# A change to a kernel

A Trainium2 kernel in raw Bass. Each change is traced through the code before it is run; then its result is given, and at the end why.

## The inputs

From the reference program:

~~~python
D_MODEL = 2048
BATCH = 1
SEQ = 512
DEPTH = 1
DEC_BATCH = 8
DEC_SEQ = 1
PAST_LEN = 2048
PAGE_SIZE = 128
HEAD_DIM = 128
N_HEADS_A = 8
N_HEADS_B = 8
DK_B = 128
DV_B = 128
WIDTH_A = N_HEADS_A * HEAD_DIM
WIDTH_B = N_HEADS_B * DV_B
MIX_WIDTH = WIDTH_A + WIDTH_B
DILATIONS = ((128, 1), (512, 4), (2048, 16))
MAX_WINDOW = 2048
ROPE_THETA = 500000.0
ROPE_DIM = HEAD_DIM // 4
CONV_WIDTH = 4
CONV_CH = 2 * N_HEADS_B * DK_B + N_HEADS_B * DV_B
CHUNK = 64
EPS = 1e-6
IN_COLS = 4 * WIDTH_A + CONV_CH + WIDTH_B + 2 * N_HEADS_B
kernel_name = 'hybrid_dilated_swa_gated_deltanet_step'
_drawn_inputs = setup_inputs
def setup_inputs(seed: int = 0) -> dict:
    key = jax.random.key(seed)
    ks = jax.random.split(key, 14)
    win_buf = min(MAX_WINDOW, PAST_LEN)
    f32 = jnp.float32
    dt = jnp.exp(jax.random.uniform(ks[10], (DEPTH, N_HEADS_B), f32, math.log(1e-3), math.log(1e-1)))
    return {
        'x_prompt': jax.random.normal(ks[0], (BATCH, SEQ, D_MODEL), f32),
        'x_sample': jax.random.normal(ks[1], (DEC_BATCH, DEC_SEQ, D_MODEL), f32),
        'cache_win_k': jax.random.normal(ks[2], (DEPTH, DEC_BATCH, win_buf, N_HEADS_A, HEAD_DIM), f32),
        'cache_win_v': jax.random.normal(ks[3], (DEPTH, DEC_BATCH, win_buf, N_HEADS_A, HEAD_DIM), f32),
        'state_conv': jax.random.normal(ks[4], (DEPTH, DEC_BATCH, CONV_WIDTH - 1, CONV_CH), f32),
        'state_delta': 0.1 * jax.random.normal(ks[5], (DEPTH, DEC_BATCH, N_HEADS_B, DK_B, DV_B), f32),
        'g_pre': 1.0 + 0.02 * jax.random.normal(ks[6], (DEPTH, D_MODEL), f32),
        'w_in': jax.random.normal(ks[7], (DEPTH, D_MODEL, IN_COLS), f32) * D_MODEL ** -0.5,
        'conv_w': jax.random.normal(ks[8], (DEPTH, CONV_WIDTH, CONV_CH), f32) * CONV_WIDTH ** -0.5,
        'a_log': jnp.log(jax.random.uniform(ks[9], (DEPTH, N_HEADS_B), f32, 1.0, 16.0)),
        'dt_bias': dt + jnp.log(-jnp.expm1(-dt)),
        'onorm_w': 1.0 + 0.02 * jax.random.normal(ks[11], (DEPTH, DV_B), f32),
        'w_out': jax.random.normal(ks[12], (DEPTH, MIX_WIDTH, D_MODEL), f32) * MIX_WIDTH ** -0.5,
        'g_post': 1.0 + 0.02 * jax.random.normal(ks[13], (DEPTH, D_MODEL), f32),
    }
def setup_inputs(seed=0):
    import zlib
    import numpy as np
    out = dict(_drawn_inputs(seed))
    spreads = {}
    factors = {}
    for name, (base, spread) in spreads.items():
        noise = np.random.default_rng([zlib.crc32(name.encode()), seed]).standard_normal(out[name].shape)
        drawn = base * np.exp(spread * noise) if base else spread * noise
        out[name] = jnp.asarray(drawn.astype(out[name].dtype))
    for name, factor in factors.items():
        out[name] = (out[name] * factor).astype(out[name].dtype)
    return out
~~~

## The kernel

This version passes the check below. Parts that the changes do not touch are left out, as marked.

~~~python
from contextlib import ExitStack
import numpy as np
import concourse.bass as bass
from concourse import mybir
F32 = mybir.dt.float32
F32R = mybir.dt.float32r
ALU = mybir.AluOpType
ACT = mybir.ActivationFunctionType
AX = mybir.AxisListType
P = 128
D = 2048
TP = 512
NB = 8
TT = TP + NB
# ... lines 15 to 17 left out
NH = 8
HD = 128
NC = TP // P
# ... lines 21 to 26 left out
SCALE = HD ** -0.5
LEVELS = 7
# ... lines 29 to 31 left out
def tables():
# ... lines 33 to 41 left out
    kk = np.arange(TP)
# ... lines 43 to 56 left out
class Chain:
    def __init__(self, eng, sem):
        self.eng, self.sem, self.base, self.off, self.n, self.per = eng, sem, 0, 0, 0, 0
    def at(self, h, first, per):
        self.off, self.n, self.per = (h - first) * per, 0, per
    def end(self, iterations):
        assert iterations == 1 or self.n == self.per, (self.n, self.per)
        self.base, self.off, self.n = self.base + iterations * self.n, 0, 0
    def link(self, ins):
        self.n += 1
        ins.then_inc(self.sem, 1)
        self.eng.wait_ge(self.sem, self.off + (self.base + self.n))
# ... lines 69 to 71 left out
def build(nc, x_prompt, x_sample, cache_k, cache_v, state_conv, state_delta, g_pre, w_in, conv_w, a_log, dt_bias,
# ... lines 73 to 79 left out
    with ExitStack() as ctx:
# ... lines 81 to 91 left out
        ident = sb("ident", [P, P])
        upper = sb("upper", [P, P])
        ones = sb("ones", [P, P])
        levels = sb("levels", [P, LEVELS, P], mybir.dt.bfloat16)
        arena = sb("arena", [P, 4096 + 2 * TT])
# ... lines 97 to 102 left out
        b_kb, b_kbT, b_kdec, b_vb, b_D, b_QK, b_U, b_T, b_Y, b_B0 = [
            arena[:, n * TP:(n + 1) * TP].rearrange("p (c d) -> p c d", c=NC) for n in range(10)]
        b_A = b_kb
        b_B = (b_B0, b_D)
        b_o = b_T
        xq = sb("xq", [P, 3 + TT])
        xk = sb("xk", [P, TT])
        xv = sb("xv", [P, TT])
        xz = sb("xz", [P, TT])
        cq = sb("cq", [P, TT])
        acc = sb("acc", [P, TT])
        ez = sb("ez", [P, TT])
        sz = sb("sz", [P, TT])
        small = sb("small", [P, 4 * P])
        S = small[:, 0:P]
# ... lines 118 to 142 left out
        sk = sb("sk", [P, 4, NC])
        oq = sb("oq", [P, NC])
        on = sb("on", [P, 2, NC])
# ... lines 146 to 160 left out
        s_in = xz[:, 0:P]
        xba = cq[0:16, :]
# ... lines 163 to 165 left out
        xres = [arena[:, 0:D], arena[:, D:2 * D]]
        qb = sb("qb", [P, WA])
        K_TILE, V_TILE = (kv[:, 0], kv[:, 1], kv[:, 0]), (kv[:, 1], kv[:, 0], qb[:])
# ... lines 169 to 184 stand in the diff
        s = {n: sem(n) for n in NAMES.split()}
        raw_in = [sem(f"w_raw_in{q}") for q in range(NQ)]
        def lo_sem(q):
# ... lines 188 to 190 left out
        def _(sp):
# ... lines 192 to 198 left out
            sp.dma_start(ident[:], c_ident).then_inc(s["c_in"], 16)
# ... lines 200 to 211 left out
            sp.dma_start(cv_s[0, :, 0:2, :], state_conv[0, :, 1:3, :]).then_inc(s["S_out"], 16)
# ... lines 213 to 311 left out
        def _(pe):
# ... lines 313 to 404 left out
            def tail_a(h):
                yield
                pe.wait_ge(s["probs_ok"], 4 * h + 4)
                for kt in range(NC):
# ... lines 409 to 413 left out
                    if kt != 2:
                        last.then_inc(s["probT_ps"], 1)
                        yield
                for kt in range(NC):
                    if kt < 3:
                        pe.wait_ge(s["probT_ok"], 3 * h + kt + 1)
# ... lines 420 to 424 left out
                last.then_inc(s["attn_ps"], 1)
            def own_b(h):
                for j in range(3):
                    yield from idle(10 if j == 0 else 8)
                    pe.wait_ge(s["proj_sb"], 8 * h + (2 * T_B + 2 * (j + 1)))
                    if j == 0 and (not isinstance(h, int) or h > 0):
                        pe.wait_ge(s["d_add"], 2 * h)
                        pe.wait_ge(s["crow_ok"], 3 * h)
                    elif j > 0:
                        pe.wait_ge(s["crow_ok"], 3 * h + j)
                    pe.transpose(MD[0:11, 1, 0:P], xq[:, 3 + TP - 3:3 + TT], ident[:]).then_inc(s["crow_ps"], 1)
            def mix_b(h):
                chunks = range(NC)
                yield
                pe.wait_ge(s["q_silu"], h + 1)
                pe.wait_ge(s["kv_silu"], 2 * h + 2)
# ... lines 441 to 455 stand in the diff
                yield from idle(2)
                pe.wait_ge(s["mix_tok"], 3 * h + 3)
                for c in chunks:
                    last = pe.transpose(mx(0)[:, c, :], b_kb[:, c, :], ident[:])
# ... lines 460 to 462 left out
                for c in chunks:
                    last = pe.matmul(mx(1)[:, c, :], xk[:, c * P:(c + 1) * P], b_kbT[:, c, :], start=True, stop=True)
                last.then_inc(s["mix_kk"], 1)
                for c in chunks:
                    last = pe.matmul(mx(2)[:, c, :], xk[:, c * P:(c + 1) * P], cq[:, c * P:(c + 1) * P], start=True,
# ... lines 468 to 471 left out
                for c in chunks:
                    last = pe.transpose(mx(0)[:, c, :], b_U[:, c, :], ident[:])
                last.then_inc(s["mix_T_ps"], 1)
                for n in range(1, LEVELS):
                    yield
                    pe.wait_ge(s["mix_B"], LEVELS * h + n + 1)
                    if n == 1:
                        pe.wait_ge(s["mix_T"], h + 1)
                        pe.wait_ge(s["mix_A"], h + 1)
# ... lines 481 to 498 stand in the diff
                        yield
                        pe.wait_ge(s["ch_S"], NC * h + c)
                        pe.matmul(MX[:, 0, 0:P], b_kbT[:, c, :], S, start=True, stop=True).then_inc(s["ch_kS"], 1)
                        if c > 1:
                            pe.wait_ge(s["ch_o1"], (NC - 1) * h + c - 1)
                        pe.matmul(MX[:, 1, 0:P], cq[:, c * P:(c + 1) * P], S, start=True, stop=True).then_inc(
                            s["ch_o_ps"], 1)
                    yield
                    if c == 0:
                        pe.wait_ge(s["mix_UT"], (2 * LEVELS - 3) * h + 2 * LEVELS - 3)
                    pe.wait_ge(s["ch_r"], NC * h + c + 1)
                    pe.matmul(MX[:, 2, 0:P], b_U[:, c, :], rr, start=True, stop=True).then_inc(s["ch_v_ps"], 1)
# ... lines 511 to 517 left out
                pe.wait_ge(s["o_n"], h + 1)
                for c in chunks:
                    last = pe.transpose(mx(0)[:, c, :], b_o[:, c, :], ident[:])
                last.then_inc(s["o_T"], 1)
            def new_scores():
                pe.wait_ge(s["qkp"], 1)
# ... lines 524 to 526 left out
                last.then_inc(s["snew_ps"], 1)
                yield
            def delta_decode(h):
# ... lines 530 to 532 left out
                pe.wait_ge(s["crow_ok"], 3 * h + 3)
# ... lines 534 to 608 left out
            for c in range(NC + 1):
                n = P if c < NC else NB
                last = pe.matmul(MD[0:n, 0, c:c + 1], acc[:, c * P:c * P + n], ones[:, 0:1], start=True, stop=True)
            last.then_inc(s["ss_y"], 1)
            pe.wait_ge(s["proj_sb"], 2 * (T_O + KT))
            for c in range(NC + 1):
                n = P if c < NC else NB
                for b in range(4):
                    if c > 0:
                        pe.wait_ge(s["y_out_ok"], 4 * (c - 1) + b + 1)
                    for k in range(4):
                        last = pe.transpose(MX[0:n, b, k * P:(k + 1) * P], gated[:, 4 * b + k, c * P:c * P + n],
                                            ident[:])
                    last.then_inc(s["y_T"], 1)
        @block.scalar
        def _(act):
            ch = Chain(act, s["act_chain"])
            def hi(T, par, q, n=P, first=False):
# ... lines 627 to 631 left out
                        act.wait_ge(s["proj_ps"], 2 * T - 2)
                act.activation(w_hi[:, par, 4 * q:4 * q + 4, 0:n], w_raw[:, q, :, 0:n], ACT.Copy).then_inc(
                    s["w_hi_ok"], 1)
# ... lines 635 to 640 stand in the diff
                n = dst.shape[0]
                act.activation(dst[:, o:o + HALF], PJ[0:n, half, 0:HALF], ACT.Copy).then_inc(s["proj_sb"], 1)
            def head(T, dsts, before, work, guards, first_split=False):
# ... lines 644 to 656 left out
            A_DST = [(xq[:], 0), (xk[:], 0), (xv[:], 0), (xz[:], 0)]
            B_DST = [(xq[:], 3), (xq[:], 3), (xq[:], 3), (xz[:], 0)]
            def guards_a(h):
                def guard(j):
                    if isinstance(h, int) and h == 0:
                        return
                    if j == 0:
                        act.wait_ge(s["scores"], 4 * h)
                        act.wait_ge(s["stash_q"], h)
                        act.wait_ge(s["stash_k"], h)
                    if j == 2:
                        act.wait_ge(s["stash_v"], h)
                    if j == 3:
                        act.wait_ge(s["z_ok"], h)
                return guard
            def guards_b(h):
                def guard(j):
                    if isinstance(h, int) and h == 0 and j == 0:
                        act.wait_ge(s["scores"], 4 * NH)
                        act.wait_ge(s["stash_q"], NH)
                        act.wait_ge(s["zero_cols"], 1)
                    elif j == 0:
                        act.wait_ge(s["conv_ok"], 3 * h)
                        act.wait_ge(s["crow_ps"], 3 * h)
                    if j in (1, 2):
                        act.wait_ge(s["conv_ok"], 3 * h + j)
                        act.wait_ge(s["crow_ps"], 3 * h + j)
                    if j == 3:
                        if isinstance(h, int) and h == 0:
                            act.wait_ge(s["z_ok"], NH)
# ... lines 687 to 692 stand in the diff
                if c == 0:
                    act.wait_ge(s["x_in"], 16 * (NC + 1))
                    act.wait_ge(s["ssum_set"], 1)
                if c > 0:
                    act.wait_ge(s["x_sq"], c)
                act.activation(junk[0:n], src, ACT.Square, accum_out=ssum[0:n, c:c + 1]).then_inc(s["x_sq"], 1)
            act.wait_ge(s["x_sq"], NC + 1)
            rsqrt(rstd[:], ssum[:], 1.0 / D, s["rstd_ok"])
            act.wait_ge(s["vec_ps"], 1)
            act.activation(vecT[:], MD[:, 0, 0:33], ACT.Copy).then_inc(s["vec_sb"], 1)
            for m in range(2):
                act.wait_ge(s["st_ps"], 12 * m + 12)
                act.activation(stT[:, 12 * m:12 * m + 12, :].rearrange("p m w -> p (m w)"), MX[:, 2 + m, 0:336],
                               ACT.Copy).then_inc(s["st_sb"], 1)
            act.wait_ge(s["vec_sb"], 1)
            act.wait_ge(s["x_sq"], NC + 1)
            for k in range(KT):
                act.wait_ge(s["hT_ps"], KT + k + 1)
                act.activation(h_hi[:, k, 0:TP], MX[:, k % 4, :], ACT.Copy, scale=vecT[:, k:k + 1]).then_inc(
# ... lines 712 to 715 left out
            def gates():
                yield from idle(8)
                act.wait_ge(s["gates_pe"], 1)
                act.activation(gt[:, 0:NC].rearrange("p c a h -> p (c a h)"), MD[:, 0, 0:64], ACT.Copy)
                act.activation(gt[0:NB, NC].rearrange("p a h -> p (a h)"), MD[0:NB, 0, 64:80], ACT.Copy).then_inc(
# ... lines 721 to 727 left out
                act.activation(gneg[:], adt[:, 0], ACT.Exp).then_inc(s["gates_act"], 1)
# ... lines 729 to 742 left out
            def own_a(h):
# ... lines 744 to 746 left out
                if not first:
                    act.wait_ge(s["k_out"], 16 * h)
                    act.wait_ge(s["row_out"], 16 * h)
                    act.wait_ge(s["qrow_out"], 16 * h)
                act.activation(ktok, mx(2), ACT.Copy).then_inc(s["ktok_ok"], 1)
                act.activation(qkrow.rearrange("p a d -> p (a d)"), MX[0:NB, 3, 0:2 * P], ACT.Copy).then_inc(
# ... lines 753 to 755 left out
                act.dma_start(kp_v[:, :, h, :], ktok).then_inc(s["k_out"], 16)
# ... lines 757 to 760 left out
                if not first:
                    act.wait_ge(s["v_out"], 32 * h)
                    act.wait_ge(s["attn_ps"], h)
                act.activation(vtok, mx(2), ACT.Copy).then_inc(s["vtok_ok"], 1)
                act.activation(vrow, MX[0:NB, 3, 0:P], ACT.Copy).then_inc(s["vtok_ok"], 1)
                yield
                act.wait_ge(s["vtok_ok"], 2 * h + 2)
                act.dma_start(vp_v[:, :, h, :], vtok).then_inc(s["v_out"], 16)
                act.dma_start(wv_s[0, :, 0, h, :], vrow).then_inc(s["v_out"], 16)
                yield from idle(3)
                act.wait_ge(s["negmax"], h + 1)
                for i in range(NC):
                    p = probs[:, i * (i + 1) // 2 * P:(i + 1) * (i + 2) // 2 * P]
                    act.activation(p, p, ACT.Exp, bias=stat[:, 0, i:i + 1], accum_out=stat[:, 1, i:i + 1]).then_inc(
                        s["expd"], 1)
            def tail_a(h):
# ... lines 777 to 783 stand in the diff
                        s["probT_ok"], 1)
                    yield
            def own_b(h):
                for j, m in enumerate((1, 2, 0)):
                    yield from idle(10 if j == 0 else 7)
                    act.wait_ge(s["crow_ps"], 3 * h + j + 1)
                    if j > 0 or not isinstance(h, int) or h > 0:
                        act.wait_ge(s["crow_out"], 32 * (3 * h + j))
                    act.activation(rows, MD[0:11, 1, 0:P], ACT.Copy).then_inc(s["crow_ok"], 1)
                    yield
                    act.wait_ge(s["conv_ok"], 3 * h + j + 1)
                    if j == 0:
                        act.wait_ge(s["z_ok"], NH)
                        if not isinstance(h, int) or h > 0:
# ... lines 798 to 816 stand in the diff
                yield
                act.wait_ge(s["mix_kbT_ps"], h + 1)
                act.activation(b_kbT, mx(0), ACT.Copy).then_inc(s["mix_kbT"], 1)
                yield from idle(3)
                act.wait_ge(s["mix_T_ps"], h + 1)
                act.activation(b_T, mx(0), ACT.Copy).then_inc(s["mix_T"], 1)
# ... lines 823 to 829 stand in the diff
                        yield
                        act.wait_ge(s["ch_o_ps"], (2 * NC - 1) * h + 2 * c)
                        act.wait_ge(s["o_sq"], NC * h + c)
                        act.activation(o1, MX[:, 1, 0:P], ACT.Copy, scale=oq[:, c:c + 1]).then_inc(s["ch_o1"], 1)
                    yield
                    act.wait_ge(s["ch_v_ps"], NC * h + c + 1)
                    act.activation(vn, MX[:, 2, 0:P], ACT.Copy).then_inc(s["ch_v"], 1)
                    yield
                    act.wait_ge(s["ch_o"], NC * h + c + 1)
                    act.activation(o1, b_o[:, c, :], ACT.Square, accum_out=on[:, 0, c:c + 1]).then_inc(
                        s["o_sq"], 1)
                act.wait_ge(s["o_sq"], NC * h + NC)
                rsqrt(on[:, 1, :], on[:, 0, :], 1.0 / HD, s["on_rs"])
            def delta_decode(h):
                yield from idle(2)
                act.wait_ge(s["d_sum"], h + 1)
                rsqrt(dd[:, 9:11, :], MD[:, 1, 0:2 * NB].rearrange("p (a b) -> p a b", a=2), 1.0, s["d_rs"])
                yield from idle(3)
                act.wait_ge(s["d_rows"], h + 1)
                rsqrt(dd[:, 10, :], MD[:, 1, 2 * P:2 * P + NB], 1.0 / HD, s["d_rs2"])
                act.activation(kvr.rearrange("p a d -> p (a d)"), MD[0:NB, 1, 0:2 * P], ACT.Copy).then_inc(
                    s["d_rows_ok"], 1)
            def attn_decode(b):
                yield from idle(16)
                act.wait_ge(s["sc_max"], b + 1)
                act.activation(pd.rearrange("p a t -> p (a t)"), MD[0:NH, 0, 0:3 * P], ACT.Exp, bias=ds[:, 1:2],
                               scale=SCALE, accum_out=ds[:, 3:4])
                act.activation(ds[:, 4:5], ds[:, 2:3], ACT.Exp).then_inc(s["p_exp"], 1)
                yield from idle(2)
                act.wait_ge(s["p_T"], b + 1)
                act.activation(pT[:].rearrange("p a h -> p (a h)"), MD[:, 0, 0:4 * NH], ACT.Copy).then_inc(
                    s["pT_ok"], 1)
            for seg in range(SEGS):
                if seg % 2 == 0:
                    hi(1, 1, seg // 2, first=True)
                if seg == 4:
# ... lines 866 to 877 stand in the diff
            copy_out(T_O - 1, 1, xz[:])
            work = [mix_b(NH - 1), delta_decode(NH - 1), attn_decode(NH - 1)]
            for n in range(40):
                for g in work:
                    next(g, None)
            act.wait_ge(s["gated_a"], NH)
            act.wait_ge(s["gated_ad"], NB)
            act.wait_ge(s["gated_b"], NH)
            act.wait_ge(s["gated_bd"], NH)
            for k in range(KT):
                act.activation(h_hi[:, k, :], gated[:, k, :], ACT.Copy).then_inc(s["g_hi"], 1)
# ... lines 889 to 898 left out
            ch.end(1)
            act.wait_ge(s["fin_rs"], 1)
            rsqrt(fin[:], fin[:], 1.0 / D, s["fin_rs"])
        @block.vector
        def _(dve):
            ch = Chain(dve, s["dve_chain"])
            link = ch.link
            def lo(T, par, q, n=P):
                dve.wait_ge(s["w_hi_ok"], 4 * T + q + 1)
                dve.tensor_tensor(w_lo[:, par, 4 * q:4 * q + 4, 0:n], w_raw[:, q, :, 0:n],
                                  w_hi[:, par, 4 * q:4 * q + 4, 0:n].bitcast(F32), ALU.subtract).then_inc(
# ... lines 910 to 944 left out
            def gates():
# ... lines 946 to 970 left out
                dve.tensor_tensor(G6[:, 4], tot, G6[:, 1], ALU.subtract).then_inc(s["gates_dve"], 1)
# ... lines 972 to 974 left out
            def rope_on(x, ps_ready, n, ok):
# ... lines 976 to 980 left out
                dve.tensor_tensor(x[0:ROT, 0:TT], t1, t2, ALU.add).then_inc(ok, 1)
            def own_a(h):
# ... lines 983 to 986 left out
                rope_on(xk, s["k_rot"], h + 1, s["k_ok"])
                yield from idle(9)
                for i in range(NC):
# ... lines 990 to 992 left out
                    dve.wait_ge(s["scores"], NC * h + i + 1)
                    if i == 0 and not first:
                        dve.wait_ge(s["probT_ps"], 3 * h)
                    link(dve.scalar_tensor_tensor(p, MX[:, i, 0:(i + 1) * P], SCALE, lnmask[:, (NC - 1 - i) * P:TP],
                                                  ALU.mult, ALU.add))
                    link(dve.tensor_reduce(stat[:, 0, i:i + 1], p, AX.X, ALU.max))
                dve.tensor_scalar(stat[:, 0, :], stat[:, 0, :], -1.0, None, ALU.mult).then_inc(s["negmax"], 1)
                yield
                yield
                dve.wait_ge(s["expd"], NC * h + NC)
                link(dve.reciprocal(stat[:, 2, :], stat[:, 1, :]))
                for i in range(NC):
                    p = probs[:, i * (i + 1) // 2 * P:(i + 1) * (i + 2) // 2 * P]
# ... lines 1006 to 1014 stand in the diff
                dve.wait_ge(s["z_ok"], h + 1)
                dve.wait_ge(s["attn_ps"], h + 1)
                dve.tensor_tensor(gated[:, h, 0:TP], MX[:, 3, :], sz[:, 0:TP], ALU.mult).then_inc(s["gated_a"], 1)
            def own_b(h):
                first = isinstance(h, int) and h == 0
                for j, m in enumerate((1, 2, 0)):
                    yield from idle(9 if j == 0 else 6)
                    dve.wait_ge(s["proj_sb"], 8 * h + (2 * T_B + 2 * (j + 1)))
                    if j == 0:
                        dve.wait_ge(s["cw_ok"], h + 1)
                        if not first:
                            dve.wait_ge(s["q_silu"], h)
                    else:
                        dve.wait_ge(s["kv_silu"], 2 * h + j)
                    w = cw[:, m, :]
                    link(dve.tensor_scalar(acc[:, 0:TP], xq[:, 0:TP], w[:, 24:25], None, ALU.mult))
                    for i in range(1, CW):
                        link(dve.scalar_tensor_tensor(acc[:, 0:TP], xq[:, i:i + TP], w[:, 24 + i:25 + i],
                                                      acc[:, 0:TP], ALU.mult, ALU.add))
                    st = w[:, 0:24].rearrange("p (b i) -> p b i", i=3)
                    link(dve.tensor_scalar(acc[:, TP:TT], st[:, :, 0], w[:, 24:25], None, ALU.mult))
                    for i in range(1, CW):
                        src = st[:, :, i] if i < 3 else xq[:, 3 + TP:3 + TT]
                        ins = dve.scalar_tensor_tensor(acc[:, TP:TT], src, w[:, 24 + i:25 + i], acc[:, TP:TT],
                                                       ALU.mult, ALU.add)
                        if i < 3:
# ... lines 1041 to 1075 stand in the diff
                dve.tensor_tensor(sk[:, 3, :], sk[:, 0, :], hg[:, 4, :], ALU.mult).then_inc(s["mix_scal"], 1)
                dve.tensor_tensor(sk[:, 2, :], sk[:, 0, :], hg[:, 0, :], ALU.mult).then_inc(s["mix_scal"], 1)
# ... lines 1078 to 1084 stand in the diff
                dve.wait_ge(s["mix_gb"], h + 1)
                link(dve.tensor_tensor(b_D, mx(3), bc(hg[:, 1, :]), ALU.subtract))
                dve.tensor_scalar(b_D, b_D, 0.0, None, ALU.min).then_inc(s["mix_arg"], 1)
                yield
                dve.wait_ge(s["mix_D"], h + 1)
                dve.wait_ge(s["mix_W"], h + 1)
                link(dve.tensor_tensor(b_D, b_D, b_QK, ALU.mult))
# ... lines 1092 to 1097 stand in the diff
                for n in range(1, LEVELS):
                    yield
                    yield
                    z = (2 * LEVELS - 3) * h + 2 * (n - 1) + 1
# ... lines 1102 to 1110 stand in the diff
                    else:
                        yield
                        dve.wait_ge(s["ch_kS"], (NC - 1) * h + c)
                        dve.scalar_tensor_tensor(rr, MX[:, 0, 0:P], hg[:, 2, c:c + 1], b_vb[:, c, :], ALU.mult,
                                                 ALU.add).then_inc(s["ch_r"], 1)
# ... lines 1116 to 1118 left out
                    if c == 0:
                        dve.wait_ge(s["S_out"], 16 * h + 16)
                        dve.tensor_copy(S, MX[:, 0, 0:P]).then_inc(s["ch_S"], 1)
                    else:
                        dve.scalar_tensor_tensor(S, S, hg[:, 5, c:c + 1], MX[:, 0, 0:P], ALU.mult,
                                                 ALU.add).then_inc(s["ch_S"], 1)
                    dve.wait_ge(s["ch_o_ps"], (2 * NC - 1) * h + 2 * c + 1)
                    if c == 0:
                        dve.tensor_scalar(b_o[:, c, :], MX[:, 3, 0:P], sk[:, 1, c:c + 1], None, ALU.mult).then_inc(
                            s["ch_o"], 1)
                    else:
                        dve.wait_ge(s["ch_o1"], (NC - 1) * h + c)
                        dve.scalar_tensor_tensor(b_o[:, c, :], MX[:, 3, 0:P], sk[:, 1, c:c + 1], o1, ALU.mult,
                                                 ALU.add).then_inc(s["ch_o"], 1)
                dve.wait_ge(s["on_rs"], h + 1)
                dve.tensor_tensor(b_o, b_o, bc(on[:, 1, :]), ALU.mult).then_inc(s["o_n"], 1)
                yield
                dve.wait_ge(s["o_T"], h + 1)
                dve.wait_ge(s["z_ok_b"], h + 1)
                dve.scalar_tensor_tensor(gated[:, NH + h, 0:TP], MX[:, 0, :], vecT[:, 32:33], sz[:, 0:TP], ALU.mult,
                                         ALU.mult).then_inc(s["gated_b"], 1)
            def new_scores():
                dve.wait_ge(s["stash_k"], NH)
                dve.wait_ge(s["stash_q"], NH)
                dve.tensor_tensor(qks[:], qS[:], kS[:], ALU.mult).then_inc(s["qkp"], 1)
                yield
                dve.wait_ge(s["snew_ps"], 1)
                dve.tensor_scalar(snew[:], MD[0:NH, 0, 0:NB], SCALE, None, ALU.mult).then_inc(s["snew_ok"], 1)
# ... lines 1147 to 1195 left out
            def attn_decode(b):
                yield from idle(8)
                for n in range(3):
                    dve.wait_ge(s["prod"], 3 * b + n + 1)
                    src = K_TILE[n]
                    dve.tensor_reduce(sc[:, n, :], src.rearrange("p (h d) -> p h d", h=NH), AX.X, ALU.add).then_inc(
# ... lines 1202 to 1206 left out
                dve.wait_ge(s["sc_T"], b + 1)
# ... lines 1208 to 1211 left out
                dve.tensor_tensor(ds[:, 2:3], ds[:, 2:3], ds[:, 0:1], ALU.subtract).then_inc(s["sc_max"], 1)
# ... lines 1213 to 1216 left out
                link(dve.tensor_tensor(ds[:, 5:6], ds[:, 3:4], ds[:, 4:5], ALU.add))
                link(dve.reciprocal(ds[:, 5:6], ds[:, 5:6]))
                link(dve.tensor_tensor(ds[:, 4:5], ds[:, 4:5], ds[:, 5:6], ALU.mult))
                dve.tensor_scalar(dg[:], ident[0:NH, 0:NH], ds[:, 4:5], None, ALU.mult)
# ... lines 1221 to 1226 left out
                link(dve.tensor_tensor(da[:], MD[:, 0, 64:64 + NH], da[:], ALU.add))
                dve.tensor_tensor(gated[:, 0:NH, TP + b], da[:], zS[:, :, b], ALU.mult).then_inc(s["gated_ad"], 1)
            for q in (0, 2):
                lo(1, 1, q)
            dve.wait_ge(s["s_loaded"], 32)
            ga, first_a = gates(), own_a(0)
# ... lines 1233 to 1246 stand in the diff
            for _ in range(40):
                for g in work:
                    next(g, None)
            for k in range(KT):
                dve.wait_ge(s["g_hi"], k + 1)
                dve.tensor_tensor(h_lo[:, k, :], gated[:, k, :], h_hi[:, k, :].bitcast(F32), ALU.subtract).then_inc(
                    s["g_lo"], 1)
            link(dve.memset(acc[:], 0.0))
            ch.end(1)
            def y_half(T, j, half):
# ... lines 1257 to 1260 left out
                link(dve.tensor_tensor(ez[:, tok], sz[:, tok], sz[:, tok], ALU.mult))
                dve.tensor_tensor(acc[:, tok], acc[:, tok], ez[:, tok], ALU.add).then_inc(s["sq_y"], 1)
# ... lines 1263 to 1270 left out
            with dve.Fori(0, KT // 2 - 1) as i:
                ch.at(i, 0, 10)
# ... lines 1273 to 1293 left out
        def _(pool):
            def lo(T, par, q, n=P):
                pool.wait_ge(s["w_hi_ok"], 4 * T + q + 1)
                pool.tensor_tensor(w_lo[:, par, 4 * q:4 * q + 4, 0:n], w_raw[:, q, :, 0:n],
                                   w_hi[:, par, 4 * q:4 * q + 4, 0:n].bitcast(F32), ALU.subtract).then_inc(
# ... lines 1299 to 1306 left out
            def own_a(h):
                yield from idle(10)
                pool.wait_ge(s["q_ok"], h + 1)
                pool.tensor_copy(qS[:, h, :], xq[:, TP:TT]).then_inc(s["stash_q"], 1)
                yield from idle(8)
                pool.wait_ge(s["k_ok"], h + 1)
                pool.tensor_copy(kS[:, h, :], xk[:, TP:TT]).then_inc(s["stash_k"], 1)
                yield from idle(8)
                pool.wait_ge(s["proj_sb"], 8 * h + 2 * T_A + 6)
                pool.tensor_copy(vS[:, h, :], xv[:, TP:TT]).then_inc(s["stash_v"], 1)
            def tail_a(h):
                yield from idle(3)
                pool.wait_ge(s["z_ok"], h + 1)
                pool.tensor_copy(zS[:, h, :], sz[:, TP:TT]).then_inc(s["stash_z"], 1)
            def own_b(h):
                if isinstance(h, int) and h == 0:
                    pool.wait_ge(s["st_sb"], 2)
                else:
                    pool.wait_ge(s["conv_ok"], 3 * h)
                pool.tensor_copy(cw[:], stT[:].rearrange("p (m h) w -> p m h w", m=3)[:, :, h, :]).then_inc(
                    s["cw_ok"], 1)
                yield
            def mix_b(h):
                pool.wait_ge(s["q_silu"], h + 1)
                pool.tensor_copy(hg[:], G6[:, :, :, h]).then_inc(s["hg_ok"], 1)
                pool.wait_ge(s["hg_ok"], h + 1)
# ... lines 1333 to 1344 stand in the diff
                pool.tensor_tensor(b_QK, upper[:].unsqueeze(1).to_broadcast((P, NC, P)),
                                   sk[:, 0, :].unsqueeze(2).to_broadcast((P, NC, P)), ALU.mult).then_inc(
                    s["mix_W"], 1)
# ... lines 1348 to 1350 left out
                for n in range(LEVELS):
# ... lines 1352 to 1355 left out
                    if n >= 3:
                        pool.wait_ge(s["mix_Y_ps"], (LEVELS - 1) * h + n - 2)
                    ins = pool.tensor_tensor(b_B[n % 2], b_A, levels[:, n, :].unsqueeze(1).to_broadcast((P, NC, P)),
                                             ALU.mult)
                    ins.then_inc(s["mix_B"], 1)
                    if n == 0:
                        pool.wait_ge(s["mix_B"], LEVELS * h + 1)
                        pool.tensor_tensor(b_U, ident[:].unsqueeze(1).to_broadcast((P, NC, P)), b_B[0],
                                           ALU.subtract).then_inc(s["mix_U0"], 1)
# ... lines 1365 to 1391 left out
                    pool.tensor_tensor(t, t, qb[:], ALU.mult).then_inc(s["prod"], 1)
# ... lines 1393 to 1443 left out
~~~

## The check

Each version is built for the chip and then run in the instruction-level simulator with its race detector on. The run must end, and the outputs must be finite and agree with the reference within bounds. A version can fail by a data race, a semaphore race, a deadlock, NaN or inf, wrong values, a read of memory that it has not written, or a refusal by the build. The simulator fills memory that was never written with NaN and refuses most reads of bytes that still belong to an earlier tile.

## Change 1, to the kernel above

~~~diff
--- before.py
+++ after.py
@@ -169,16 +169,20 @@
         PJ = ctx.enter_context(nc.psum_tensor("PJ", [P, 2, TP], F32))
         MX = ctx.enter_context(nc.psum_tensor("MX", [P, 4, TP], F32))
         MD = ctx.enter_context(nc.psum_tensor("MD", [P, 2, TP], F32))
+        def blocks(x, n, odd):
+            return x.rearrange("p (k a s) -> p k a s", a=2, s=1 << n)[:, :, odd, :]
+        def all_blocks(x, n, odd):
+            return x.rearrange("p c (k a s) -> p (c k) a s", a=2, s=1 << n)[:, :, odd, :]
         def mx(n):
             return MX[:, n].rearrange("p (c d) -> p c d", c=NC)
         NAMES = """c_in x_in s_loaded adt_in x_sq x_scaled hT_ps hT_hi hT_lo vec_ps vec_sb st_ps st_sb consts w_hi_ok w_lo_dve
         w_lo_pool w_used proj_ps proj_sb
            q_rot q_ok k_rot k_ok k_T ktok_ok k_out v_T vtok_ok v_out row_out qrow_out
-        scores negmax expd probs_ok probT_ps probT_ok attn_ps z_exp z_ok gated_a stash_q stash_k stash_v stash_z
-        act_chain dve_chain cw_ok crow_ps crow_ok crow_out conv_ok conv_exp kv_silu q_silu sq_ok mix_T1 mix_ss
+        scores negmax expd probs_ok probT_ps probT_ok attn_ps z_sig z_ok gated_a stash_q stash_k stash_v stash_z
+        act_chain dve_chain cw_ok crow_ps crow_ok crow_out conv_ok conv_sig kv_silu q_silu mix_T1 mix_ss
         mix_scal mix_gb mix_gr mix_tok mix_kbT_ps mix_kbT mix_arg mix_D mix_W mix_kk mix_qk mix_A mix_QK mix_B
         mix_U0 mix_T_ps mix_T mix_Y_ps mix_Y mix_Z mix_UT ch_kS ch_r ch_v_ps ch_v ch_S_ps ch_o_ps ch_S ch_o1 ch_o
-        o_sq o_n o_T gated_b z_exp_b z_ok_b S_out hg_ok snew_ps snew_ok qkp qb_in kb0_in kb1_in kb2_in prod red sc_T
+        o_sq o_n o_T gated_b z_sig_b z_ok_b S_out hg_ok snew_ps snew_ok qkp qb_in kb0_in kb1_in kb2_in prod red sc_T
         sc_max p_exp p_norm p_T pT_ok vb0_in vb1_in vb2_in pv_ps gated_ad dkq d_sum d_vec d_rows d_rows_ok d_vexp
         d_outer d_add S0_in S0_scaled S0_out gated_bd g_hi g_lo sq_y ss_y y_T xr_in0 xr_in1 y_out_ok y_out memset_ok
         ssum_set zero_cols gates_pe gates_act gates_dve rstd_ok mix_rs on_rs d_rs d_rs2 fin_rs"""
@@ -441,15 +445,12 @@
                 for c in chunks:
                     pe.transpose(mx(0)[:, c, :], xk[:, c * P:(c + 1) * P], ident[:])
                 for c in chunks:
+                    last = pe.transpose(mx(2)[:, c, :], cq[:, c * P:(c + 1) * P], ident[:])
+                last.then_inc(s["mix_T1"], 1)
+                for c in chunks:
                     last = pe.transpose(mx(1)[:, c, :], xv[:, c * P:(c + 1) * P], ident[:])
                 last.then_inc(s["mix_T1"], 1)
                 yield
-                pe.wait_ge(s["sq_ok"], 2 * h + 2)
-                for n, sq in enumerate((b_o, b_Y)):
-                    for c in chunks:
-                        last = pe.matmul(MX[:, 2, n * NC + c:n * NC + c + 1], sq[:, c, :], ones[:, 0:1], start=True,
-                                         stop=True)
-                last.then_inc(s["mix_ss"], 1)
                 pe.wait_ge(s["mix_gr"], h + 1)
                 pe.matmul(MX[:, 3, :], ones[:], b_B0.rearrange("p c d -> p (c d)"), start=True, stop=True).then_inc(
                     s["mix_gb"], 1)
@@ -481,18 +482,21 @@
                     else:
                         pe.wait_ge(s["mix_UT"], (2 * LEVELS - 3) * h + 2 * (n - 1))
                     for c in chunks:
-                        last = pe.matmul(mx(1)[:, c, :], b_B[n % 2][:, c, :], b_T[:, c, :], start=True, stop=True)
+                        last = pe.matmul(blocks(mx(1)[:, c, :], n, 0), b_B[n % 2][:, c, :],
+                                         blocks(b_T[:, c, :], n, 0), start=True, stop=True)
                     last.then_inc(s["mix_Y_ps"], 1)
                     yield
                     pe.wait_ge(s["mix_Y"], (LEVELS - 1) * h + n)
                     if n == 1:
                         pe.wait_ge(s["mix_QK"], h + 1)
                     for c in chunks:
-                        last = pe.matmul(mx(2)[:, c, :], b_Y[:, c, :], b_U[:, c, :], start=True, stop=True)
+                        last = pe.matmul(blocks(mx(2)[:, c, :], n, 1), b_Y[:, c, :], blocks(b_U[:, c, :], n, 1),
+                                         start=True, stop=True)
                     last.then_inc(s["mix_Z"], 1)
                     if n < LEVELS - 1:
                         for c in chunks:
-                            last = pe.matmul(mx(3)[:, c, :], b_U[:, c, :], b_Y[:, c, :], start=True, stop=True)
+                            last = pe.matmul(blocks(mx(3)[:, c, :], n, 0), b_U[:, c, :],
+                                             blocks(b_Y[:, c, :], n, 0), start=True, stop=True)
                         last.then_inc(s["mix_Z"], 1)
                 for c in chunks:
                     if c > 0:
@@ -635,6 +639,10 @@
             def rsqrt(out, in_, scale, ok):
                 ch.link(act.activation(out, in_, ACT.Ln, scale=scale, bias=EPS))
                 act.activation(out, out, ACT.Exp, scale=-0.5).then_inc(ok, 1)
+            def sigmoid(out, in_, ok):
+                ch.link(act.activation(out, in_, ACT.Exp, scale=-1.0))
+                ch.link(act.activation(out, out, ACT.Ln, bias=1.0))
+                act.activation(out, out, ACT.Exp, scale=-1.0).then_inc(ok, 1)
             def copy_out(T, half, dst, off=0):
                 act.wait_ge(s["proj_ps"], 2 * T + half + 1)
                 o = off + half * HALF
@@ -687,6 +695,7 @@
                         else:
                             act.wait_ge(s["z_ok_b"], h)
                 return guard
+            act.preload_act_table_set("natural_log_exp_and_others")
             for c in range(NC + 1):
                 n = P if c < NC else NB
                 src = xin[:, c, :] if c < NC else xs_in
@@ -777,7 +786,7 @@
                 yield
                 act.wait_ge(s["proj_sb"], 8 * h + 2 * T_A + 8)
                 act.wait_ge(s["k_ok"], h + 1)
-                act.activation(ez[:], xz[:], ACT.Exp, scale=-1.0).then_inc(s["z_exp"], 1)
+                sigmoid(ez[:], xz[:], s["z_sig"])
                 for n, (o, w) in enumerate(((0, 4), (4, 3), (7, 3))):
                     act.wait_ge(s["probT_ps"], 3 * h + n + 1)
                     act.activation(probT[:, o * P:(o + w) * P], MX[:, n, 0:w * P], ACT.Copy).then_inc(
@@ -798,19 +807,24 @@
                             act.wait_ge(s["z_ok_b"], h)
                     else:
                         act.wait_ge(s["kv_silu"], 2 * h + j)
-                    act.activation(ez[:], acc[:], ACT.Exp, scale=-1.0).then_inc(s["conv_exp"], 1)
+                    sigmoid(ez[:], acc[:], s["conv_sig"])
                     act.wait_ge(s["crow_ok"], 3 * h + j + 1)
                     act.dma_start(cv_p[0, 0, :, bass.ds((h + m * NH) * P, P)], rows[0:3]).then_inc(s["crow_out"], 16)
                     act.dma_start(cv_s[0, :, 2, bass.ds((h + m * NH) * P, P)], rows[3:11]).then_inc(
                         s["crow_out"], 16)
             def mix_b(h):
                 yield
+                act.wait_ge(s["mix_T1"], 2 * h + 1)
+                for n, x in enumerate((0, 2)):
+                    for c in range(NC):
+                        act.activation((b_o, b_Y)[n][:, c, :], mx(x)[:, c, :], ACT.Square,
+                                       accum_out=sk[:, n, c:c + 1]).then_inc(s["mix_ss"], 1)
                 act.wait_ge(s["q_silu"], h + 1)
                 act.wait_ge(s["proj_sb"], 8 * h + 2 * T_B + 8)
-                act.activation(ez[:], xz[:], ACT.Exp, scale=-1.0).then_inc(s["z_exp_b"], 1)
-                yield
-                act.wait_ge(s["mix_ss"], h + 1)
-                rsqrt(sk[:, 0:2, :], MX[:, 2, 0:2 * NC].rearrange("p (a c) -> p a c", a=2), 1.0, s["mix_rs"])
+                sigmoid(ez[:], xz[:], s["z_sig_b"])
+                yield
+                act.wait_ge(s["mix_ss"], 2 * NC * h + 2 * NC)
+                rsqrt(sk[:, 0:2, :], sk[:, 0:2, :], 1.0, s["mix_rs"])
                 yield
                 act.wait_ge(s["mix_arg"], h + 1)
                 act.activation(b_D, b_D, ACT.Exp).then_inc(s["mix_D"], 1)
@@ -823,7 +837,7 @@
                 for n in range(1, LEVELS):
                     yield
                     act.wait_ge(s["mix_Y_ps"], (LEVELS - 1) * h + n)
-                    act.activation(b_Y, mx(1), ACT.Copy).then_inc(s["mix_Y"], 1)
+                    act.activation(all_blocks(b_Y, n, 0), all_blocks(mx(1), n, 0), ACT.Copy).then_inc(s["mix_Y"], 1)
                     yield
                 for c in range(NC):
                     if c > 0:
@@ -866,12 +880,18 @@
                     copy_out(0, 0, xba)
             ga, first_a = gates(), own_a(0)
             head(T_A, A_DST, (xba, 0), [ga, first_a], guards_a(0))
+            ch.end(1)
             with act.Fori(1, NH) as h:
+                ch.at(h, 1, 2)
                 head(4 * h + T_A, A_DST, A_DST[3], [tail_a(h - 1), own_a(h)], guards_a(h))
+            ch.end(NH - 1)
             head(T_B, B_DST, A_DST[3], [tail_a(NH - 1), own_b(0)], guards_b(0))
             ch.end(1)
+            act.wait_ge(s["gated_a"], NH)
+            act.wait_ge(s["k_out"], 16 * NH)
+            act.wait_ge(s["v_out"], 32 * NH)
             with act.Fori(1, NH) as h:
-                ch.at(h, 1, 4)
+                ch.at(h, 1, 12)
                 head(4 * h + T_B, B_DST, B_DST[3],
                      [mix_b(h - 1), own_b(h), delta_decode(h - 1), attn_decode(h - 1)], guards_b(h))
             ch.end(NH - 1)
@@ -1006,9 +1026,7 @@
                     dve.tensor_scalar(p, p, stat[:, 2, i:i + 1], None, ALU.mult).then_inc(s["probs_ok"], 1)
             def tail_a(h):
                 yield from idle(2)
-                dve.wait_ge(s["z_exp"], h + 1)
-                link(dve.tensor_scalar(ez[:], ez[:], 1.0, None, ALU.add))
-                link(dve.reciprocal(ez[:], ez[:]))
+                dve.wait_ge(s["z_sig"], h + 1)
                 dve.wait_ge(s["stash_v"], h + 1)
                 dve.tensor_tensor(sz[:], xz[:], ez[:], ALU.mult).then_inc(s["z_ok"], 1)
                 yield from idle(3)
@@ -1041,35 +1059,29 @@
                             link(ins)
                     ins.then_inc(s["conv_ok"], 1)
                     yield from idle(2)
-                    dve.wait_ge(s["conv_exp"], 3 * h + j + 1)
-                    link(dve.tensor_scalar(ez[:], ez[:], 1.0, None, ALU.add))
-                    ins = dve.reciprocal(ez[:], ez[:])
                     if j < 2:
-                        link(ins)
+                        dve.wait_ge(s["conv_sig"], 3 * h + j + 1)
+                    if j < 2:
                         if j == 0 and not first:
                             dve.wait_ge(s["mix_qk"], h)
                         if j == 0 and first:
                             dve.wait_ge(s["scores"], NC * NH)
                             dve.wait_ge(s["stash_k"], NH)
                         if j == 1 and not first:
-                            dve.wait_ge(s["mix_T1"], h)
+                            dve.wait_ge(s["mix_T1"], 2 * h)
                         if j == 1 and first:
                             dve.wait_ge(s["v_T"], NH)
                             dve.wait_ge(s["stash_v"], NH)
                         dve.tensor_tensor((xk, xv)[j][:], acc[:], ez[:], ALU.mult).then_inc(s["kv_silu"], 1)
-                    else:
-                        link(ins)
             def bc(col):
                 return col.unsqueeze(2).to_broadcast((P, NC, P))
             def mix_b(h):
+                dve.wait_ge(s["conv_sig"], 3 * h + 3)
                 dve.tensor_tensor(cq[:], acc[:], ez[:], ALU.mult).then_inc(s["q_silu"], 1)
                 yield
                 yield
-                dve.wait_ge(s["z_exp_b"], h + 1)
-                link(dve.tensor_scalar(ez[:], ez[:], 1.0, None, ALU.add))
-                link(dve.reciprocal(ez[:], ez[:]))
+                dve.wait_ge(s["z_sig_b"], h + 1)
                 dve.tensor_tensor(sz[:], xz[:], ez[:], ALU.mult).then_inc(s["z_ok_b"], 1)
-                dve.wait_ge(s["mix_ss"], h + 1)
                 dve.wait_ge(s["hg_ok"], h + 1)
                 dve.wait_ge(s["mix_rs"], h + 1)
                 link(dve.tensor_scalar(sk[:, 1, :], sk[:, 1, :], SCALE, None, ALU.mult))
@@ -1078,7 +1090,7 @@
                 dve.tensor_tensor(oq[:], sk[:, 1, :], hg[:, 3, :], ALU.mult).then_inc(s["mix_scal"], 1)
                 dve.wait_ge(s["mix_scal"], 3 * h + 3)
                 yield
-                dve.wait_ge(s["mix_T1"], h + 1)
+                dve.wait_ge(s["mix_T1"], 2 * h + 2)
                 dve.tensor_tensor(b_kb, mx(0), bc(sk[:, 2, :]), ALU.mult).then_inc(s["mix_tok"], 1)
                 dve.tensor_tensor(b_kdec, mx(0), bc(sk[:, 3, :]), ALU.mult).then_inc(s["mix_tok"], 1)
                 dve.tensor_tensor(b_vb, mx(1), bc(hg[:, 0, :]), ALU.mult).then_inc(s["mix_tok"], 1)
@@ -1092,6 +1104,7 @@
                 yield
                 dve.wait_ge(s["mix_kk"], h + 1)
                 dve.tensor_tensor(b_A, mx(1), b_D, ALU.mult).then_inc(s["mix_A"], 1)
+                dve.memset(all_blocks(b_Y, 1, 1), 0.0)
                 dve.wait_ge(s["mix_qk"], h + 1)
                 dve.tensor_tensor(b_QK, mx(2), b_D, ALU.mult).then_inc(s["mix_QK"], 1)
                 yield from idle(2)
@@ -1102,9 +1115,13 @@
                     dve.wait_ge(s["mix_Z"], z)
                     if n < LEVELS - 1:
                         dve.wait_ge(s["mix_Z"], z + 1)
-                    dve.tensor_tensor(b_U, b_U, mx(2), ALU.subtract).then_inc(s["mix_UT"], 1)
                     if n < LEVELS - 1:
-                        dve.tensor_tensor(b_T, b_T, mx(3), ALU.subtract).then_inc(s["mix_UT"], 1)
+                        dve.memset(all_blocks(b_Y, n + 1, 1), 0.0)
+                    u = all_blocks(b_U, n, 1)
+                    dve.tensor_tensor(u, u, all_blocks(mx(2), n, 1), ALU.subtract).then_inc(s["mix_UT"], 1)
+                    if n < LEVELS - 1:
+                        t = all_blocks(b_T, n, 0)
+                        dve.tensor_tensor(t, t, all_blocks(mx(3), n, 0), ALU.subtract).then_inc(s["mix_UT"], 1)
                 for c in range(NC):
                     if c == 0:
                         dve.tensor_copy(rr, b_vb[:, 0, :]).then_inc(s["ch_r"], 1)
@@ -1233,14 +1250,14 @@
             head(T_A, [ga, first_a])
             ch.end(1)
             with dve.Fori(1, NH) as h:
-                ch.at(h, 1, 15)
+                ch.at(h, 1, 13)
                 head(4 * h + T_A, [tail_a(h - 1), own_a(h)])
             ch.end(NH - 1)
             head(T_B, [tail_a(NH - 1), own_b(0), new_scores()])
             ch.end(1)
             dve.wait_ge(s["stash_z"], NH)
             with dve.Fori(1, NH) as h:
-                ch.at(h, 1, 53)
+                ch.at(h, 1, 45)
                 head(4 * h + T_B, [mix_b(h - 1), own_b(h), delta_decode(h - 1), attn_decode(h - 1)])
             ch.end(NH - 1)
             work = [mix_b(NH - 1), delta_decode(NH - 1), attn_decode(NH - 1)]
@@ -1333,12 +1350,7 @@
                 pool.tensor_tensor(b_B0, ident[:].unsqueeze(1).to_broadcast((P, NC, P)),
                                    hg[:, 1, :].unsqueeze(2).to_broadcast((P, NC, P)), ALU.mult).then_inc(
                     s["mix_gr"], 1)
-                kk, qq = xk[:, 0:TP].rearrange("p (c d) -> p c d", c=NC), cq[:, 0:TP].rearrange("p (c d) -> p c d", c=NC)
-                pool.wait_ge(s["kv_silu"], 2 * h + 2)
-                pool.tensor_tensor(b_o, kk, kk, ALU.mult).then_inc(s["sq_ok"], 1)
-                yield
-                pool.wait_ge(s["q_silu"], h + 1)
-                pool.tensor_tensor(b_Y, qq, qq, ALU.mult).then_inc(s["sq_ok"], 1)
+                yield
                 yield
                 yield
                 pool.wait_ge(s["mix_scal"], 3 * h + 1)
~~~

### Trace

1. Hunks in order.
- Helpers `blocks` and `all_blocks`. Semaphores: `z_exp`, `conv_exp`, `z_exp_b` become `*_sig`; `sq_ok` goes.
- PE `mix_b`: q chunks transposed into MX bank 2, a second `mix_T1` increment; the norm matmuls and their `sq_ok` wait go.
- PE levels: half-width matmuls into banks 1, 2, 3.
- ACT: `sigmoid` (Exp, Ln, Exp; two links); a table preload; `tail_a`, `own_b`, `mix_b` use it; `mix_b` squares banks 0 and 2 into `b_o`, `b_Y` with sums in `sk`; the `b_Y` copy covers even blocks; chain counts 2 and 12; three waits before the second loop.
- DVE: add and reciprocal on `ez` removed; `mix_T1` values doubled; `b_Y` memsets; half-width U/T updates; counts 13 and 45.
- Pool: squares removed.

2. ACT chain. The first `ch.end(1)` folds earlier links into `base`. In the A loop, `tail_a` has one sigmoid, 2 links, and printed `own_a` has none: `ch.at(h, 1, 2)` agrees. In `head(T_B)`, 2 + 3·2 links are issued with `off` 0, then `ch.end(1)`. The B loop has `own_b` 6, `mix_b` 2 + 1 + 1, `delta_decode` 2: total 12, as written. The old figure, 4, is the same four rsqrts.

3. DVE chain. `tail_a` loses 2: 15 to 13. `own_b` loses 2 for each of three j (6), `mix_b` loses 2: 53 − 8 = 45. Both agree.

4. `mix_T1`. PE now adds 2 per head, the first after k and q transposes, the second after v. ACT waits `2 * h + 1`, reading banks 0 and 2 while PE may write bank 1, a different bank. DVE waits `2 * h + 2`. `own_b` j = 1 waits `2 * h` before overwriting `xv`: for h = 1 that is 2, the v transposes of head 0. For h = 7 it is 14, head 6's second increment. All close.

5. Could ACT waiting on `mix_T1` so early deadlock? PE yields once in `mix_b`, then needs `q_silu` and `kv_silu`. DVE raises `q_silu` at the start of `mix_b` after `conv_sig` 3h+3, which ACT's `own_b(h)` issued in the preceding head. ACT's wait is also after one yield. `tail_a` has the same relation: ACT waits on `probT_ps` after one yield, and PE's `tail_a` raises it after one yield. The bodies of `head` are left out, but no cycle appears in the printed lines.

6. Bank 2 reuse. Before head 0's q transposes, PE itself waited for all `probT_ok`. For later heads, `q_silu` comes from DVE after its previous `mix_b`, which includes waits on `ch_o_ps` and `on_rs`; `on_rs` follows ACT's last `vn` read. The later qk write to bank 2 follows PE's wait on `mix_tok` 3h+3, which DVE raises after `mix_rs`, hence after ACT's squares. DVE reads of bank 0 also follow `mix_rs`, so no ACT/DVE collision there. Bank 3's `mix_gb` write no longer follows `sq_ok`, but its former DVE readers precede `q_silu` on DVE's FIFO queue.

7. Square outputs. `(b_o, b_Y)[n]` pairs k with `sk[:, 0]`, q with `sk[:, 1]`. Eight increments per head; the wait is `2 * NC * h + 2 * NC`: 8, 16, ..., 64. The in-place rsqrt follows. Does overwriting `sk`, `b_o` or `b_Y` race with head h−1? PE's o transposes and Z matmuls precede these transposes, and the Trainium skill's TensorE page says matmuls complete in program order. DVE's reads of `sk` precede `q_silu`; Pool's `b_QK` read was met by DVE's `mix_W` wait. `accum_out` overwrites, as the repeated `on[:, 0, c]` use with no clear requires.

8. First use of the arena by ACT in head 0. The regions can alias probabilities or token staging. ACT now waits `gated_a` 8, `k_out` 128, `v_out` 256; DMA totals are 16 and 32 per head, so they are exact. `gated_a` comes from DVE's `tail_a(7)`, whose inputs ACT already issued in `head(T_B)`; no cycle there. The exact aliases of other buffers are in omitted lines.

9. `ez` and `acc`. Sigmoid j = 1, 2 waits `kv_silu` 2h+j; j = 0 waits `z_ok_b`, and `mix_b` waits `q_silu`. The A-phase `ez` reader in `tail_a`, DVE's `sz` product, is covered by `guards_a` j = 3, `z_ok`, for heads 0 to 6, and for head 7 by the `z_ok` wait for `NH` in `own_b` j = 0. The convolution's next write of `acc` follows `kv_silu` or `q_silu`, themselves after `conv_sig`. Removing DVE's j = 2 wait is made good by `conv_sig` 3h+3 at `mix_b`. exp(−ln(1+exp(−x))) is the sigmoid; each intermediate in-place step is linked.

10. Triangular algebra. `b_D` takes `mx(3)` minus the row gate, g_j − g_i, and `upper` masks it, so A is upper. At level n, B has even-block rows and odd-block columns. U and T are block diagonal at size 2^n. Y = B^T T has odd rows, even columns, so only even T columns need to move. Y^T U changes odd U columns, and U^T Y changes even T columns. The parities 0, 1, 0 match the updates. For n = 1 there are 32 groups of 2 columns per chunk; for n = 6 one group of 64. Merging (c k) has one stride: 32·4 = 128, and at n = 6 it is 128. Unwritten PSUM columns are never read by the matching slices.

11. Odd columns of `b_Y` must be zero, because PE reads all of it as stationary. Level 1: DVE memsets after `mix_rs` (so after the squares) and before `mix_QK`; PE waits `mix_QK` before Z. Level n+1: the memset follows `mix_Z` z and z+1, so PE is done with old Y, and precedes both `mix_UT` increments; PE waits `2 * (n - 1)` of them before the next Y. For h = 0, n = 2 this is 2; n = 6 is 10, and the chain start waits 11. DVE is strict FIFO per the Trainium skill's PSUM page, so the increment follows the memset. At level 1 the memset and ACT's `b_Y` copy write the same buffer: is that a race? Odd blocks against even blocks share no byte. It closes if accesses are compared by bytes.

12. Pool: removed squares drop reads of `xk`, `cq`. The remaining `xk` rewrite waits `mix_qk`, and `cq`'s rewrite follows `ch_o_ps`. The yield count is kept at three. The `q_silu` wait remains at the top.

13. Legality. Half-width matmuls stay within a bank; VectorE takes one PSUM input; Pool touches no PSUM. `natural_log_exp_and_others` holds both exp and ln by the Trainium skill's ScalarE page. How the builder treats `preload_act_table_set` and `bias=1.0` is not printed.

14. No fault follows from the printed lines. The riskiest new access is the full-width PE read of `b_Y` with half written by ACT and half by DVE, closed by `pe.wait_ge(s["mix_QK"], h + 1)` at level 1 and the `mix_UT` waits later. The forecast is a pass, with residual risk in omitted aliases and in interleaved-byte checking.

Verdict before the run: it passes the check (chance of passing: 82 in 100).

### Result

The version passed the check.

## Why change 1 passed

A near version failed with a data race:

~~~text
RaceCondition: Single-core race (core 0)
WRITE(arena) without proper synchronization with prior op READ(arena) that updates v_out to 240, but this WRITE only waited on v_out >= 224. The prior op is SDMA packets on HWDGE queue of Activation (qActDynamicHW) engines 0,1,2,3,4,5,6,7,8,9,10,11,12,13,14,15 (#38 on engine 0).
[cut]
~~~

From that version to this one:

~~~diff
--- before.py
+++ after.py
@@ -888,4 +888,7 @@
             head(T_B, B_DST, A_DST[3], [tail_a(NH - 1), own_b(0)], guards_b(0))
             ch.end(1)
+            act.wait_ge(s["gated_a"], NH)
+            act.wait_ge(s["k_out"], 16 * NH)
+            act.wait_ge(s["v_out"], 32 * NH)
             with act.Fori(1, NH) as h:
                 ch.at(h, 1, 12)
~~~

Change 1 makes ACT write `b_o` and `b_Y`, which are `arena` slices, early in `mix_b(0)`. The direct guard, `act.wait_ge(s["mix_T1"], 2 * h + 1)`, says nothing about the output DMAs of the last A head. These are issued from ACT's own queue, but issuing a DMA does not complete it. The Trainium skill's DMA page states the rule: only the full semaphore count means that the transfer is done.

Each A head adds 32 to `v_out`, so eight heads make 256. ACT's last `own_a` wait, `act.wait_ge(s["v_out"], 32 * h)` at h = 7, reaches 224. The `vp_v` store from `vtok` then lifts the count to 240, and the `wv_s` store from `vrow` to 256.

The near version lacks the three waits before the second loop. Its message names exactly 224 waited and 240 needed, an `arena` read by a DMA on `qActDynamicHW`. The write is likely the first Square into `b_o` or `b_Y`; the message does not name it, and the layout of `vtok` is not printed. `act.wait_ge(s["v_out"], 32 * NH)` waits for 256 and closes this. The `gated_a` and `k_out` waits may do the like for other users of the region, whose layout is not printed; no run shows either one missing alone.

Before the change Pool wrote those squares; what ordered Pool there is in left-out lines.

On a chip. No chip run of this version is shown, and a pass in the simulator leaves that open.

The trace in hindsight. The forecast was right. Step 8 decided it: it found that ACT's first early use of the arena can meet token staging, and that the count 256 covers eight heads at 32 each. Recounted: ACT links 6 + 4 + 2 = 12, DVE links 53 − 8 = 45, `mix_ss` 8 per head, `mix_UT` 11 per head. Step 8 rested on left-out lines for the aliases; steps 5 and 13 rested on left-out `head` bodies and on unseen builder behaviour of the preload. The pass settles, for the simulator, the preload, the early `mix_T1` wait and the interleaved writes of `b_Y` by ACT and DVE.

To carry over. When a write into a reused SBUF region moves to another engine, check that this engine is ordered after the completion of every DMA still reading the region, including DMAs it issued itself, for example by a wait, directly or through an engine that has itself waited, for the full final count: a loop's `32 * h` wait stops one trip short.
